# Staged finishing of the adaLN modulation vectors (transpose plus row sum), a reordered start-up, smaller ones constants, and ScalarE squared ReLU

A Trainium2 kernel in Tile, reviewed for correctness before it was run.

## The reference

~~~python
import math
import jax, jax.numpy as jnp
from jax import lax
import numpy as np
D_MODEL = 2048
BATCH = 1
SEQ = 256
DEPTH = 2
HEAD_DIM = 128
N_HEADS_TOTAL = D_MODEL // HEAD_DIM
N_FOX = N_HEADS_TOTAL // 2
N_DIFF = N_HEADS_TOTAL - N_FOX
FOX_WIDTH = N_FOX * HEAD_DIM
DIFF_WIDTH = N_DIFF * HEAD_DIM
MIX_WIDTH = FOX_WIDTH + DIFF_WIDTH
DIFF_QK_DIM = HEAD_DIM // 2
D_FF = 4 * D_MODEL
ROPE_THETA = 500000.0
ROT_DIM = DIFF_QK_DIM // 4
BLOCK_Q = 128
ALPHA = (2.0 * DEPTH) ** 0.25
BETA = (8.0 * DEPTH) ** -0.25
LN_EPS = 1e-5
RMS_EPS = 1e-5
ADA_SCALE = 0.5
_SIZES = [FOX_WIDTH, FOX_WIDTH, FOX_WIDTH, N_FOX, DIFF_WIDTH, DIFF_WIDTH, DIFF_WIDTH]
IN_COLS = sum(_SIZES)
_SPLITS = [int(v) for v in np.cumsum(_SIZES)[:-1]]
kernel_name = "hybrid_fox_diffattn_deepnorm_adaln"
def _layernorm(x, g, b):
    xf = x.astype(jnp.float32)
    mu = jnp.mean(xf, axis=-1, keepdims=True)
    var = jnp.mean(jnp.square(xf - mu), axis=-1, keepdims=True)
    y = (xf - mu) * lax.rsqrt(var + LN_EPS) * g.astype(jnp.float32) + b.astype(jnp.float32)
    return y.astype(x.dtype)
def _rope(x, cos, sin):
    half = ROT_DIM // 2
    c = cos[:, :, None, None, :]
    s = sin[:, :, None, None, :]
    x1 = x[..., :half]
    x2 = x[..., half:ROT_DIM]
    return jnp.concatenate([x1 * c - x2 * s, x2 * c + x1 * s, x[..., ROT_DIM:]], axis=-1)
def _lambda_init(layer_idx):
    return 0.8 - 0.6 * math.exp(-0.3 * layer_idx)
def _mixer(h, cos, sin, w_in, b_f, lq1, lk1, lq2, lk2, subln_g, w_o, lam_init):
    B, S, _ = h.shape
    f32 = jnp.float32
    proj = (h @ w_in).astype(f32)
    fq, fk, fv, ff, dq, dk, dv = jnp.split(proj, _SPLITS, axis=-1)
    fq = fq.reshape(B, S, N_FOX, HEAD_DIM)
    fk = fk.reshape(B, S, N_FOX, HEAD_DIM)
    fv = fv.reshape(B, S, N_FOX, HEAD_DIM)
    log_f = jax.nn.log_sigmoid(ff + b_f.astype(f32))
    fcum = jnp.cumsum(log_f, axis=1).transpose(0, 2, 1)
    dq = _rope(dq.reshape(B, S, N_DIFF, 2, DIFF_QK_DIM), cos, sin)
    dk = _rope(dk.reshape(B, S, N_DIFF, 2, DIFF_QK_DIM), cos, sin)
    dv = dv.reshape(B, S, N_DIFF, HEAD_DIM)
    lam = (jnp.exp(jnp.sum(lq1.astype(f32) * lk1.astype(f32)))
           - jnp.exp(jnp.sum(lq2.astype(f32) * lk2.astype(f32))) + lam_init)
    fox_scale = HEAD_DIM ** -0.5
    diff_scale = DIFF_QK_DIM ** -0.5
    key_pos = jnp.arange(S)
    def block(i):
        start = i * BLOCK_Q
        q_pos = start + jnp.arange(BLOCK_Q)
        causal = key_pos[None, :] <= q_pos[:, None]
        fq_b = lax.dynamic_slice_in_dim(fq, start, BLOCK_Q, axis=1)
        fc_b = lax.dynamic_slice_in_dim(fcum, start, BLOCK_Q, axis=2)
        s1 = (jnp.einsum('bqhd,bkhd->bhqk', fq_b, fk) * fox_scale
              + fc_b[:, :, :, None] - fcum[:, :, None, :])
        p1 = jax.nn.softmax(jnp.where(causal, s1, -jnp.inf), axis=-1)
        fox_o = jnp.einsum('bhqk,bkhd->bqhd', p1, fv)
        dq_b = lax.dynamic_slice_in_dim(dq, start, BLOCK_Q, axis=1)
        s2 = jnp.einsum('bqhcd,bkhcd->bhcqk', dq_b, dk) * diff_scale
        p2 = jax.nn.softmax(jnp.where(causal, s2, -jnp.inf), axis=-1)
        a = p2[:, :, 0] - lam * p2[:, :, 1]
        diff_o = jnp.einsum('bhqk,bkhd->bqhd', a, dv)
        return fox_o, diff_o
    fox_o, diff_o = lax.map(block, jnp.arange(S // BLOCK_Q))
    fox_o = jnp.moveaxis(fox_o, 0, 1).reshape(B, S, FOX_WIDTH)
    diff_o = jnp.moveaxis(diff_o, 0, 1).reshape(B, S, N_DIFF, HEAD_DIM)
    diff_o = diff_o * lax.rsqrt(jnp.mean(jnp.square(diff_o), axis=-1, keepdims=True) + RMS_EPS)
    diff_o = (diff_o * subln_g.astype(f32) * (1.0 - lam_init)).reshape(B, S, DIFF_WIDTH)
    mixed = jnp.concatenate([fox_o, diff_o], axis=-1).astype(h.dtype)
    return mixed @ w_o
def _mlp(h, w_up, w_down):
    return jnp.square(jax.nn.relu(h @ w_up)) @ w_down
def setup_inputs(seed: int = 0) -> dict:
    key = jax.random.key(seed)
    ks = jax.random.split(key, 20)
    f32 = jnp.float32
    x = jax.random.normal(ks[0], (BATCH, SEQ, D_MODEL), f32)
    c = jax.random.normal(ks[1], (BATCH, D_MODEL), f32)
    positions = jnp.broadcast_to(jnp.arange(SEQ, dtype=jnp.int32)[None, :], (BATCH, SEQ))
    w_ada = jax.random.normal(ks[2], (DEPTH, D_MODEL, 6 * D_MODEL), f32) * (ADA_SCALE * D_MODEL ** -0.5)
    b_ada = jax.random.normal(ks[3], (DEPTH, 6 * D_MODEL), f32) * 0.02
    col_scale = jnp.concatenate([
        jnp.ones((2 * FOX_WIDTH,), f32), jnp.full((FOX_WIDTH,), BETA, f32),
        jnp.ones((N_FOX + 2 * DIFF_WIDTH,), f32), jnp.full((DIFF_WIDTH,), BETA, f32)])
    w_in = jax.random.normal(ks[4], (DEPTH, D_MODEL, IN_COLS), f32) * (D_MODEL ** -0.5) * col_scale
    b_f = 2.0 + 0.5 * jax.random.normal(ks[5], (DEPTH, N_FOX), f32)
    lambda_q1 = jax.random.normal(ks[6], (DEPTH, DIFF_QK_DIM), f32) * 0.1
    lambda_k1 = jax.random.normal(ks[7], (DEPTH, DIFF_QK_DIM), f32) * 0.1
    lambda_q2 = jax.random.normal(ks[8], (DEPTH, DIFF_QK_DIM), f32) * 0.1
    lambda_k2 = jax.random.normal(ks[9], (DEPTH, DIFF_QK_DIM), f32) * 0.1
    subln_g = 1.0 + 0.02 * jax.random.normal(ks[10], (DEPTH, HEAD_DIM), f32)
    w_o = jax.random.normal(ks[11], (DEPTH, MIX_WIDTH, D_MODEL), f32) * (MIX_WIDTH ** -0.5) * BETA
    ln1_g = 1.0 + 0.02 * jax.random.normal(ks[12], (DEPTH, D_MODEL), f32)
    ln1_b = 0.02 * jax.random.normal(ks[13], (DEPTH, D_MODEL), f32)
    w_up = jax.random.normal(ks[14], (DEPTH, D_MODEL, D_FF), f32) * (D_MODEL ** -0.5)
    w_down = jax.random.normal(ks[15], (DEPTH, D_FF, D_MODEL), f32) * (D_FF ** -0.5) * BETA
    ln2_g = 1.0 + 0.02 * jax.random.normal(ks[16], (DEPTH, D_MODEL), f32)
    ln2_b = 0.02 * jax.random.normal(ks[17], (DEPTH, D_MODEL), f32)
    return {"x": x, "c": c, "positions": positions, "w_ada": w_ada, "b_ada": b_ada,
            "w_in": w_in, "b_f": b_f, "lambda_q1": lambda_q1, "lambda_k1": lambda_k1,
            "lambda_q2": lambda_q2, "lambda_k2": lambda_k2, "subln_g": subln_g,
            "w_o": w_o, "ln1_g": ln1_g, "ln1_b": ln1_b, "w_up": w_up, "w_down": w_down,
            "ln2_g": ln2_g, "ln2_b": ln2_b}
def reference(x, c, positions, w_ada, b_ada, w_in, b_f, lambda_q1, lambda_k1,
              lambda_q2, lambda_k2, subln_g, w_o, ln1_g, ln1_b, w_up, w_down,
              ln2_g, ln2_b):
    inv_freq = ROPE_THETA ** (-jnp.arange(0, ROT_DIM, 2, dtype=jnp.float32) / ROT_DIM)
    ang = positions.astype(jnp.float32)[:, :, None] * inv_freq
    cos, sin = jnp.cos(ang), jnp.sin(ang)
    c_act = jax.nn.silu(c)
    for l in range(DEPTH):
        mod = c_act @ w_ada[l] + b_ada[l]
        sh_a, sc_a, g_a, sh_m, sc_m, g_m = jnp.split(mod[:, None, :], 6, axis=-1)
        h = x * (1.0 + sc_a) + sh_a
        y = _mixer(h, cos, sin, w_in[l], b_f[l], lambda_q1[l], lambda_k1[l],
                   lambda_q2[l], lambda_k2[l], subln_g[l], w_o[l], _lambda_init(l))
        x = _layernorm(ALPHA * x + (1.0 + g_a) * y, ln1_g[l], ln1_b[l])
        h = x * (1.0 + sc_m) + sh_m
        y = _mlp(h, w_up[l], w_down[l])
        x = _layernorm(ALPHA * x + (1.0 + g_m) * y, ln2_g[l], ln2_b[l])
    return x
_drawn_inputs = setup_inputs
def setup_inputs(seed=0):
    import zlib
    import numpy as np
    out = dict(_drawn_inputs(seed))
    spreads = {}
    factors = {'b_f': 198.592,
     'lambda_q1': 39.584,
     'lambda_k1': 4.29,
     'lambda_q2': 7.972,
     'lambda_k2': 4.619,
     'subln_g': 8.0}
    for name, (base, spread) in spreads.items():
        noise = np.random.default_rng([zlib.crc32(name.encode()), seed]).standard_normal(out[name].shape)
        drawn = base * np.exp(spread * noise) if base else spread * noise
        out[name] = __import__('jax').numpy.asarray(drawn.astype(out[name].dtype))
    for name, factor in factors.items():
        out[name] = (out[name] * factor).astype(out[name].dtype)
    return out
~~~

## The kernel before

This version passed the check below.

Parts that the change does not touch are left out, as marked.

~~~python
import math
from contextlib import ExitStack
import numpy as np
import concourse.bass as bass
import concourse.tile as tile
from concourse import mybir
from concourse.masks import make_identity
from concourse._compat import with_exitstack
F32 = mybir.dt.float32
F32R = mybir.dt.float32r
I32 = mybir.dt.int32
AF = mybir.ActivationFunctionType
ALU = mybir.AluOpType
PSUM = bass.MemoryType.PSUM
P = 128
D = 2048
S = 256
NT = S // P
KT = D // P
DEPTH = 2
HD = 128
NF = 8
ND = 8
FW = NF * HD
DFF = 4 * D
GRP = 2048
ROT = 16
HALF = ROT // 2
THETA = 500000.0
ALPHA = (2.0 * DEPTH) ** 0.25
LN_EPS = 1e-5
RMS_EPS = 1e-5
BIG = 1e30
CW = 512
OFF_FQ, OFF_FK, OFF_FV = 0, FW, 2 * FW
OFF_FF = 3 * FW
OFF_DQ = OFF_FF + NF
OFF_DK = OFF_DQ + FW
OFF_DV = OFF_DK + FW
RAW_BUFS = 7
W_BUFS = 3
G_BUFS = 10
E1_BUFS = 8
E2_BUFS = 5
PASSES = [(0, 4), (4, 8), (8, 12), (12, 16)]
SKIP = 2
AHEAD = 10
TAIL = (8, 12)
OTAIL = 8
HOLDS = {(0, 3): 6, (1, 0): 12, (1, 3): 12}
LEAD = 8
WAIT = ((50, 0), (40, 40))
GAP = 2
PREP = 3
FSTART = 3
STEP = ((2, 2), (2, 2))
RATES = ((0.8, 0.8, 1.0, 0.6, 1.2), (1.1, 0.53, 0.64, 0.25))
def lambda_init(layer):
    return 0.8 - 0.6 * math.exp(-0.3 * layer)
def short(v, bits):
    m, e = math.frexp(v)
    return math.ldexp(float(round(m * 2**bits)), e - bits)
@with_exitstack
def decoder(ctx: ExitStack, tc: tile.TileContext, x, c, positions, w_ada, b_ada, w_in, b_f,
            lambda_q1, lambda_k1, lambda_q2, lambda_k2, subln_g, w_o, ln1_g, ln1_b, w_up, w_down,
            ln2_g, ln2_b, out):
    nc = tc.nc
    const = ctx.enter_context(tc.tile_pool(name="const", bufs=1))
    big = ctx.enter_context(tc.tile_pool(name="big", bufs=1))
    wp = ctx.enter_context(tc.tile_pool(name="wp", bufs=1))
    gp = ctx.enter_context(tc.tile_pool(name="gp", bufs=1))
    sm = ctx.enter_context(tc.tile_pool(name="sm", bufs=2))
    psum = ctx.enter_context(tc.tile_pool(name="psum", bufs=4, space=PSUM))
    def bank():
        return psum.tile([P, 512], F32, tag="bank", name="bank", bufs=4)
    def mm():
        return psum.tile([P, 512], F32, tag="mm", name="mm", bufs=4)
    def g4(shape, name, dtype=F32):
        return gp.tile(shape, dtype, tag="g4", name=name, bufs=G_BUFS)
    def e1(shape, name, dtype=F32):
        return sm.tile(shape, dtype, tag="e1", name=name, bufs=E1_BUFS)
    def e2(shape, name):
        return sm.tile(shape, F32, tag="e2", name=name, bufs=E2_BUFS)
    crow = e1([KT, P], "crow")
    nc.sync.dma_start(crow, c.rearrange("b (a p) -> (b a) p", p=P))
    ident = const.tile([P, P], F32, name="ident")
    make_identity(nc, ident)
    pc = bank()
    nc.tensor.transpose(pc[:, 0:KT], crow, ident[0:KT, 0:KT])
    cact = const.tile([P, KT], F32, name="cact")
    nc.scalar.activation(cact, pc[:, 0:KT], AF.Silu)
    xacc = big.tile([P, NT, D], F32, name="xacc")
    ones = const.tile([P, P], F32, name="ones")
    nc.vector.memset(ones, 1.0)
    ones_r = const.tile([P, P], F32R, name="ones_r")
    nc.vector.tensor_copy(ones_r, ones)
    badaT = []
    def bias_T(l):
        r1 = e1([96, P], "r1")
        nc.sync.dma_start(r1, b_ada[l].rearrange("(a p) -> a p", p=P))
        pv = bank()
        nc.tensor.transpose(pv[:, 0:96], r1, ident[0:96, 0:96])
        bT = const.tile([P, 96], F32, name=f"badaT{l}")
        nc.vector.tensor_copy(bT, pv[:, 0:96])
        badaT.append(bT)
    def split_w(raw, a, b, into=None):
        if into is None:
            wh = wp.tile([P, a, b], F32R, tag="wh", name="wh", bufs=W_BUFS)
            wl = wp.tile([P, a, b], F32R, tag="wl", name="wl", bufs=W_BUFS)
        else:
            wh, wl = into
# ... lines 112 to 114 left out
    def wload(src, a, b, into=None):
        raw = wp.tile([P, a, b], F32, tag="raw", name="raw", bufs=RAW_BUFS)
        nc.sync.dma_start(raw, src)
        return split_w(raw, a, b, into)
    def ada_add(acc, raw, kt, fresh):
        k = cact[:, kt:kt + 1]
        if fresh:
            nc.vector.tensor_scalar(acc, raw, k, None, ALU.mult)
        else:
            nc.vector.scalar_tensor_tensor(acc, raw, k, acc, ALU.mult, ALU.add)
    def ada_T(l, vec, kt0):
        acc = gp.tile([P, 2, CW], F32, tag="acc", name="acc", bufs=1)
        for kt in range(KT):
            raw = wp.tile([P, 2, CW], F32, tag="raw", name="rawa", bufs=RAW_BUFS)
            rows = w_ada[l, kt * P:(kt + 1) * P, :].rearrange("p (v n) -> p v n", n=D)
            nc.sync.dma_start(raw, rows[:, vec:vec + 2, kt0 * P:kt0 * P + CW])
            ada_add(acc, raw, kt, kt == 0)
            if kt < KT - 1:
                yield 1
        def finish():
            ps = bank()
            for f in range(8):
                nc.tensor.matmul(ps[:, f:f + 1], lhsT=acc[:, f // 4, (f % 4) * P:(f % 4 + 1) * P],
                                 rhs=ones[:, 0:1], start=True, stop=True)
            for i in range(2):
                s0 = (vec + i) * KT + kt0
                nc.vector.scalar_tensor_tensor(modT[l, vec + i][:, kt0:kt0 + 4], ps[:, 4 * i:4 * i + 4], float(i),
                                               badaT[l][:, s0:s0 + 4], ALU.add, ALU.add)
        pending[(l, vec, kt0)] = finish
        yield 1
    def ada_G(l, vec):
        gates[l, vec] = []
        for half in range(2):
            c0 = vec * D + half * 1024
            acc = gp.tile([P, 1024], F32, tag="acc", name="acc", bufs=1)
            nc.gpsimd.memset(acc, 0.0)
            nc.sync.dma_start(acc[0:1, :], b_ada[l:l + 1, c0:c0 + 1024])
            for kt in range(KT):
                raw = wp.tile([P, 1024], F32, tag="raw", name="rawa", bufs=RAW_BUFS)
                nc.sync.dma_start(raw, w_ada[l, kt * P:(kt + 1) * P, c0:c0 + 1024])
                ada_add(acc, raw, kt, False)
                if kt < KT - 1:
                    yield 1
            hi, lo = split_w(acc.unsqueeze(1), 1, 1024)
            g = g4([P, 1024], f"gate{l}_{vec}_{half}")
            gates[l, vec].append(g)
            def finish(g=g, hi=hi, lo=lo):
                for q in range(2):
                    qs = slice(q * CW, (q + 1) * CW)
                    ps = bank()
                    nc.tensor.matmul(ps, lhsT=ones_r, rhs=hi[:, 0, qs], start=True, stop=False)
                    nc.tensor.matmul(ps, lhsT=ones_r, rhs=lo[:, 0, qs], start=False, stop=True)
                    nc.scalar.activation(g[:, qs], ps, AF.Identity, bias=ones[:, 0:1])
            pending[(l, vec, "gate", half)] = finish
            yield 1
    modT = {}
    gates = {}
    ready = set()
    pending = {}
    side = []
    rate = [0.0, 0.0]
    later = []
    hold = [0]
    nop = lambda: None
    def want_mod(l, vec, kts=range(0, KT, 4)):
        for v in (vec, vec + 1):
            if (l, v) not in modT:
                modT[l, v] = const.tile([P, KT], F32, name=f"mod{l}_{v}")
        return [ada_T(l, vec, kt0) for kt0 in kts]
    def side_rate(per_block):
        rate[0] = per_block
    def settle(*keys):
        for k in keys or list(pending):
            if k in pending:
                pending.pop(k)()
                ready.add(k)
    def side_pop():
        settle()
        try:
            return next(side[0])
        except StopIteration:
            side.pop(0)
            return 0
    def side_step():
        rate[1] += rate[0]
        while rate[1] >= 1.0 and side:
            rate[1] -= side_pop()
        if not side:
            rate[1] = 0.0
    def side_flush():
        while side:
            side_pop()
        settle()
    def gate_part(key, half):
        side_until(key + ("gate", half))
        return gates[key][half]
    def side_until(*keys):
        while True:
            settle(*keys)
            if all(k in ready for k in keys):
                break
            side_pop()
    tasks = []
    count = [0]
    def spawn(gen, after=0):
        tasks.append([count[0] + after, gen])
    def run_tasks(now=None):
        for t in list(tasks):
            if t[0] <= count[0] or now:
                try:
                    t[0] = count[0] + next(t[1])
                except StopIteration:
                    tasks.remove(t)
    def finish_tasks():
        while tasks:
            run_tasks(True)
    def block(src, a, b, into=None, quiet=False):
        count[0] += 1
        run_tasks()
        settle()
        if hold[0] > 0:
            hold[0] -= 1
        elif not quiet:
            side_step()
        if later:
            later.pop(0)()
        return wload(src, a, b, into)
    def mm3(o, hi, lo, wh, wl, start, stop):
        nc.tensor.matmul(o, lhsT=hi, rhs=wh, start=start, stop=False)
        nc.tensor.matmul(o, lhsT=hi, rhs=wl, start=False, stop=False)
        nc.tensor.matmul(o, lhsT=lo, rhs=wh, start=False, stop=stop)
    def proj(po, lhs, wrows, c0, kt0, kt1, first=True, last=True):
        for kb in range(kt0, kt1, 2):
            wh, wl = block(wrows(kb, 2, c0, CW), 2, CW)
            need_h(kb + AHEAD)
            for j in range(2):
                kt = kb + j
                for t in range(NT):
                    mm3(po[t], lhs(kt, 0, t), lhs(kt, 1, t), wh[:, j, :], wl[:, j, :],
                        first and kt == kt0, last and kt == kt1 - 1)
    def proj_T(po, hT, wrows, c0, kt0, kt1, first=True, last=True):
        for kb in range(kt0, kt1, 2):
            wh, wl = block(wrows(kb, 2, c0, CW), 2, CW)
            need_h(kb + AHEAD)
            for j in range(2):
                kt = kb + j
                for f in range(4):
                    cs = slice(f * P, (f + 1) * P)
                    o = po[f // 2][:, (f % 2) * S:(f % 2 + 1) * S]
                    nc.tensor.matmul(o, lhsT=wh[:, j, cs], rhs=hT[:, kt, 0, :],
                                     start=first and kt == kt0 and f % 2 == 0, stop=False)
                    nc.tensor.matmul(o, lhsT=wh[:, j, cs], rhs=hT[:, kt, 1, :], start=False, stop=False)
                    nc.tensor.matmul(o, lhsT=wl[:, j, cs], rhs=hT[:, kt, 0, :], start=False,
                                     stop=last and kt == kt1 - 1 and f % 2 == 1)
    def proj_tail(po, lhs, wrows, c0, kt0, kt1, done):
        room = big.tile([P, 4, 2, 2, CW], F32R, tag="hT", name="room")
        ws = []
        for i, kb in enumerate(range(kt0, kt1, 2)):
            ws.append(block(wrows(kb, 2, c0, CW), 2, CW, (room[:, i, 0], room[:, i, 1]) if i < 4 else None))
        for t in range(NT):
            for kt in range(kt0, kt1):
# ... lines 276 to 281 left out
            return w[kb * P:(kb + a) * P, c0:c0 + n].rearrange("(a p) n -> p a n", p=P)
        return f
    mask = const.tile([P, 2, P], F32, name="mask")
    tri = const.tile([P, 2, P], F32, name="tri")
    sel = const.tile([P, NF], F32, name="sel")
    FL = const.tile([P, S], F32R, name="FL")
    FG = const.tile([P, S], F32, name="FG")
    rowc = const.tile([4 * NF, 5], F32, name="rowc")
    mhalf = const.tile([P, 2], F32, name="mhalf")
    sinT = const.tile([P, NT, HALF], F32, name="sinT")
    cosT = const.tile([P, NT, HALF], F32, name="cosT")
    neglam = const.tile([P, DEPTH], F32, name="neglam")
    subg = const.tile([P, DEPTH], F32, name="subg")
    bfb = const.tile([P, DEPTH, NF], F32, name="bfb")
    lnT = const.tile([P, 4, DEPTH, KT], F32, name="lnT")
    def constants():
        nc.gpsimd.memset(mhalf, -0.5)
        nc.gpsimd.memset(mask, 0.0)
        nc.gpsimd.affine_select(out=mask[:, 1, :], in_=mask[:, 1, :], compare_op=ALU.is_ge, fill=BIG,
                                base=0, pattern=[[-1, P]], channel_multiplier=1)
        nc.gpsimd.memset(tri, 1.0)
        nc.gpsimd.affine_select(out=tri[:, 0, :], in_=tri[:, 0, :], compare_op=ALU.is_ge, fill=0.0,
                                base=0, pattern=[[1, P]], channel_multiplier=-1)
        nc.gpsimd.memset(sel, 0.0)
        nc.gpsimd.memset(FL.bitcast(F32), 0.0)
        nc.gpsimd.memset(FG, 0.0)
        for i in range(4):
            nc.gpsimd.affine_select(out=sel, in_=sel, compare_op=ALU.not_equal, fill=1.0, base=-NF * i,
                                    pattern=[[-1, NF]], channel_multiplier=1)
        nc.gpsimd.memset(rowc, 1.0)
        for i in range(4):
            for base, sign in ((-NF * i, 1), (NF * (i + 1) - 1, -1)):
                nc.gpsimd.affine_select(out=rowc[:, i:i + 1], in_=rowc[:, i:i + 1], compare_op=ALU.is_ge,
                                        fill=0.0, base=base, pattern=[[0, 1]], channel_multiplier=sign)
        nc.gpsimd.affine_select(out=rowc[:, 4:5], in_=rowc[:, 4:5], compare_op=ALU.is_ge, fill=0.0,
                                base=-2 * NF, pattern=[[0, 1]], channel_multiplier=1)
        pos_i = const.tile([P, NT], I32, name="pos_i")
        nc.sync.dma_start(pos_i, positions[0].rearrange("(t p) -> p t", p=P))
        yield
        bias_T(0)
        yield
        pos_f = const.tile([P, NT], F32, name="pos_f")
        nc.vector.tensor_copy(pos_f, pos_i)
        inv_freq = np.float32(THETA) ** (-np.arange(0, ROT, 2, dtype=np.float32) / np.float32(ROT))
        shp = [P, NT, HALF]
        ang = const.tile(shp, F32, name="ang")
        for i in range(HALF):
            nc.vector.tensor_scalar(ang[:, :, i], pos_f, float(inv_freq[i]), None, ALU.mult)
        RND = 1.5 * 2.0**23
        turn = const.tile(shp, F32, name="turn")
        nc.vector.tensor_scalar(turn, ang, 1.0 / (2 * math.pi), None, ALU.mult)
        nc.vector.tensor_scalar(turn, turn, RND, None, ALU.add)
        nc.vector.tensor_scalar(turn, turn, -RND, None, ALU.add)
        th = const.tile(shp, F32, name="th")
        nc.vector.tensor_scalar(th, turn, RND * 2.0**11, None, ALU.add)
        nc.vector.tensor_scalar(th, th, -RND * 2.0**11, None, ALU.add)
        tl = const.tile(shp, F32, name="tl")
        nc.vector.tensor_sub(tl, turn, th)
# ... lines 340 to 342 left out
        for part, coef in ((th, c1), (tl, c1), (th, c2), (tl, c2), (turn, c3)):
            nc.vector.scalar_tensor_tensor(ang, part, -coef, ang, ALU.mult, ALU.add)
        PI_IN = 3.1415925
        nc.vector.tensor_scalar(ang, ang, PI_IN, -PI_IN, ALU.min, ALU.max)
        nc.scalar.activation(sinT, ang, AF.Sin)
        nc.scalar.activation(cosT, ang, AF.Sin, scale=0.5)
        nc.vector.tensor_mul(cosT, cosT, cosT)
        nc.vector.tensor_scalar(cosT, cosT, -2.0, 1.0, ALU.mult, ALU.add)
        r2 = e1([P, P], "r2")
        for i, v in enumerate((ln1_g, ln1_b, ln2_g, ln2_b)):
            nc.sync.dma_start(r2[i * 32:(i + 1) * 32], v.rearrange("l (a p) -> (l a) p", p=P))
            yield
        pv = bank()
        nc.tensor.transpose(pv[:, 0:P], r2, ident)
        nc.vector.tensor_copy(lnT, pv[:, 0:P].rearrange("p (v l a) -> p v l a", v=4, l=DEPTH))
        nc.sync.dma_start(bfb, b_f.rearrange("(o l) n -> o l n", o=1).broadcast_to([P, DEPTH, NF]))
        yield
        nc.sync.dma_start(subg, subln_g.rearrange("l p -> p l"))
        yield
        dots = const.tile([P, 2, DEPTH], F32, name="dots")
        for i, (a, b) in enumerate(((lambda_q1, lambda_k1), (lambda_q2, lambda_k2))):
            ta = e1([P, DEPTH, 64], "ta")
            tb = e1([P, DEPTH, 64], "tb")
            for dst, v in ((ta, a), (tb, b)):
                nc.sync.dma_start(dst, v.rearrange("(o l) n -> o l n", o=1).broadcast_to([P, DEPTH, 64]))
                yield
            nc.vector.tensor_mul(ta, ta, tb)
            nc.vector.reduce_sum(dots[:, i, :], ta, axis=mybir.AxisListType.X)
        ex = const.tile([P, 2, DEPTH], F32, name="ex")
        nc.scalar.activation(ex, dots, AF.Exp)
        nc.vector.tensor_sub(neglam, ex[:, 1, :], ex[:, 0, :])
        for l in range(DEPTH):
            nc.vector.tensor_scalar(neglam[:, l:l + 1], neglam[:, l:l + 1], -lambda_init(l), None, ALU.add)
            nc.vector.tensor_scalar(subg[:, l:l + 1], subg[:, l:l + 1], 1.0 - lambda_init(l), None, ALU.mult)
        bias_T(1)
    h_steps = [None, KT, KT]
    def need_h(upto):
        while h_steps[1] < min(upto, h_steps[2]):
            h_steps[1] = next(h_steps[0])
    turned = {}
    def turn(k2):
        pt = bank().rearrange("p (a s) -> p a s", a=2)
        for j in range(2):
            for t in range(NT):
                nc.tensor.transpose(pt[:, j, t * P:(t + 1) * P],
                                    xacc[:, t, (k2 + j) * P:(k2 + j + 1) * P], ident)
        return pt
    def make_h(hT, A, B, kt0, kt1, coef=None):
        for k2 in range(kt0, kt1, 2):
            if coef is not None and k2 % 4 == 0:
                coef(k2)
            pt = turned.pop(k2) if k2 in turned else turn(k2)
            h32 = e2([P, 2, S], "h32")
            for j in range(2):
                kt = k2 + j
                nc.scalar.activation(h32[:, j, :], pt[:, j, :], AF.Identity,
                                     bias=B[:, kt:kt + 1], scale=A[:, kt:kt + 1])
            nc.vector.tensor_copy(hT[:, k2:k2 + 2, 0, :], h32)
            nc.vector.tensor_sub(hT[:, k2:k2 + 2, 1, :], h32, hT[:, k2:k2 + 2, 0, :].bitcast(F32))
            yield k2 + 2
    def add_gated(po, key, ch, stats, last, tiles=range(NT)):
        g = gate_part(key, ch // 2)[:, (ch % 2) * CW:(ch % 2 + 1) * CW]
# ... lines 405 to 411 left out
    def row_stats(stats, t):
        mv = sm.tile([P, 2], F32, tag="mv", name="mv")
        nc.vector.bn_aggr(mv, stats[:, t])
        ve = sm.tile([P, 1], F32, tag="ve", name="ve")
        nc.vector.tensor_scalar(ve, mv[:, 1:2], LN_EPS, None, ALU.add)
        rs = sm.tile([P, 1], F32, tag="rs", name="rs")
        nc.gpsimd.tensor_tensor(rs, ve, mhalf[:, 0:1], ALU.pow)
        return mv[:, 0:1], rs
    def normalize(t, q, mean, rs):
        xs = xacc[:, t, q * CW:(q + 1) * CW]
        nc.vector.tensor_scalar(xs, xs, mean, rs, ALU.subtract, ALU.mult)
    def norm_first(stats):
        ms = row_stats(stats, 0)
        for q in range(4):
            normalize(0, q, *ms)
    def norm_h(stats, A, B, coef, key, end=KT):
        ms = [None] + [row_stats(stats, t) for t in range(1, NT)]
        hT = big.tile([P, KT, 2, S], F32R, tag="hT", name="hT")
        def steps():
            for q in range(4):
                for t in range(1, NT):
                    normalize(t, q, *ms[t])
                yield from make_h(hT, A, B, q * 4, q * 4 + 4, coef)
        h_steps[:] = [steps(), 0, end]
        hold[0] = HOLDS[key]
        need_h(AHEAD)
        return hT
    def affine_later(g, b):
        def piece(ch):
# ... lines 441 to 445 left out
            for t in range(NT):
                xs = xacc[:, t, cs]
                nc.vector.scalar_tensor_tensor(xs, xs, ALPHA, gb, ALU.mult, ALU.mult)
                nc.vector.scalar_tensor_tensor(xs, bb, ALPHA, xs, ALU.mult, ALU.add)
        pieces = [lambda ch=ch: piece(ch) for ch in range(4)]
        return pieces
    def do_later(pieces, wait=4, every=2):
        later.extend([nop] * wait)
        for p in pieces:
            later.extend([p] + [nop] * every)
# ... lines 456 to 485 left out
    def softmax_rows(ps, qt):
# ... lines 487 to 489 left out
        mn = sm.tile([P, 1], F32, tag="mn", name="mn", bufs=4)
        nc.vector.tensor_tensor_reduce(s, ps, m, 1.0, 3.0e38, ALU.add, ALU.min, mn)
        su = sm.tile([P, 1], F32, tag="su", name="su", bufs=4)
        nc.scalar.activation(s, s, AF.Exp, bias=mn, scale=-1.0, accum_out=su)
        rs = sm.tile([P, 1], F32, tag="rs4", name="rs", bufs=4)
        nc.vector.reciprocal(rs, su)
        return s, rs
    def probs_T(p0, p1):
# ... lines 498 to 501 left out
        pT = sm.tile([P, 3 * P], F32, tag="pT", name="pT", bufs=2)
# ... lines 503 to 528 left out
    def diff_head(l, h, qT, kT, V, MX):
# ... lines 530 to 554 left out
        ms = sm.tile([P, NT], F32, tag="ms", name="ms")
# ... lines 556 to 559 left out
        ri = sm.tile([P, NT], F32, tag="ri", name="ri")
# ... lines 561 to 582 left out
    def forget(l, hT):
        raw = wp.tile([P, KT, NF], F32, tag="raw", name="fraw", bufs=RAW_BUFS)
        nc.sync.dma_start(raw, w_in[l, :, OFF_FF:OFF_FF + NF].rearrange("(a p) n -> p a n", p=P))
        wf = wp.tile([P, KT, 2 * NF], F32R, tag="wh", name="wf", bufs=W_BUFS)
# ... lines 587 to 601 left out
        z = sm.tile(shp, F32, tag="fz", name="z", bufs=1)
        nc.vector.tensor_add(z, pf[:, 0:NT * NF].rearrange("p (t n) -> p t n", t=NT),
                             bfb[:, l, :].unsqueeze(1).broadcast_to(shp))
        e = sm.tile(shp, F32, tag="fe", name="e", bufs=1)
        u = sm.tile(shp, F32, tag="fu", name="u", bufs=1)
# ... lines 607 to 609 left out
        lf = sm.tile([P, NT, 4, NF], F32, tag="fl", name="lf", bufs=1)
# ... lines 611 to 617 left out
        R = 4 * NF
# ... lines 619 to 636 left out
    def mixer(l, hT, gate_key, stats, passes, done):
# ... lines 638 to 649 left out
        if len(passes) > 1:
            early = big.tile([P, 4, NT, CW], F32, tag="hm", name="early", bufs=2)
        def slot(name):
            if early is not None and name in ("dq0", "dk0", "dq1", "dk1"):
                return early[:, ("dq0", "dk0", "dq1", "dk1").index(name)]
            return g4([P, NT, CW], name)
        def chunk(name, kt0=None, kt1=None, hold=False):
            if kt0 is None:
                kt0, kt1 = (passes[-1][0] if name in part or name in held else 0), KT
            c0, scale = where[name]
            fresh = name not in held
            po = [mm() for _ in range(NT)] if fresh else held.pop(name)
            if name in ("fq0", "fk0", "fq1", "fk1"):
                proj_T(po, hT, wr, c0, kt0, kt1, fresh, not hold)
            else:
                proj(po, lhs, wr, c0, kt0, kt1, fresh, not hold)
            if hold:
                held[name] = po
                return None
            if name not in part:
                r = part[name] = slot(name)
                for t in range(NT):
                    if scale is None:
                        nc.scalar.copy(r[:, t, :], po[t])
                    else:
                        nc.scalar.mul(r[:, t, :], po[t], scale)
            else:
                r = part[name]
                for t in range(NT):
                    if scale is None:
                        nc.vector.tensor_add(r[:, t, :], po[t], r[:, t, :])
                    else:
                        nc.vector.scalar_tensor_tensor(r[:, t, :], po[t], scale, r[:, t, :], ALU.mult, ALU.add)
            return r
        held = {}
        names = [name for name, _, _ in cols[:len(cols) - SKIP]]
        for i, (kt0, kt1, before) in enumerate(passes):
            before()
            if i < len(passes) - 1:
                first = list(held)
                rest = [n for n in names if n not in held]
                tail = rest[-2:] if i < len(passes) - 2 else names[:2]
                for name in first + [n for n in rest if n not in tail] + tail:
                    chunk(name, kt0, kt1, name in tail)
        side_rate(RATES[l][0])
        V = [chunk(f"dv{i}") for i in range(2)]
        need_h(KT)
        spawn(forget(l, hT))
        def prep(raw, name, res):
            rope(raw)
            yield PREP
            res.append(heads_T(raw, name))
        def pair(g):
            qk = []
# ... lines 704 to 708 left out
        def diff_later(h, qk, V):
            yield from diff_head(l, h, *qk, V, MXd)
        def fox_later(h, qk, V, FR):
            yield from fox_head(h, *qk, V, FR[0], MXf)
        def fr_later(g, res):
            FR = g4([P, 4, S], "FR", F32R)
            nc.vector.tensor_mul(FR, FG.unsqueeze(1).broadcast_to([P, 4, S]),
                                 sel[:, g * 4:g * 4 + 4].unsqueeze(2).broadcast_to([P, 4, S]))
            res.append(FR)
            yield 0
        MXd = MXf = None
        for g in range(2):
            qk = pair(g)
            if g == 0:
                MXd = big.tile([P, 8, 2, S], F32R, tag="hm", name="MXd", bufs=2)
# ... lines 724 to 726 left out
        V = [chunk(f"fv{i}") for i in range(2)]
        for g in range(2):
            FR = []
            qk = [chunk(f"f{n}{g}").rearrange("p t (h s) -> p (t h) s", h=2) for n in ("q", "k")]
            spawn(fr_later(g, FR))
            if g == 0:
                MXf = big.tile([P, 8, 2, S], F32R, tag="hm", name="MXf", bufs=2)
# ... lines 734 to 738 left out
        wo = rows_of(w_o[l])
        def finish(ch, po, t):
            add_gated(po, gate_key, ch, stats, True, [t])
            done(t)
        for chs in ((0, 1), (2,), (3,)):
            pos = [[mm() for _ in range(NT)] for _ in chs]
            final_ch = chs == (3,)
            for kt0 in (8, 0):
                if kt0 == 0:
                    finish_tasks()
                for ch, po in zip(chs, pos):
                    end = kt0 + 8 - (OTAIL if final_ch and kt0 == 0 else 0)
                    proj(po, lhs_o, wo, ch * CW, kt0, end, kt0 == 8, kt0 == 0 and not final_ch)
            if final_ch:
                proj_tail(pos[0], lhs_o, wo, 3 * CW, 8 - OTAIL, 8, lambda t: finish(3, pos[0], t))
            else:
                for ch, po in zip(chs, pos):
                    add_gated(po, gate_key, ch, stats, True)
    def mlp(l, hT, gate_key, stats, done, halves, pieces):
        wu = rows_of(w_up[l])
        def up(c0, kt0, kt1):
            pu = [mm(), mm(), bank(), bank()]
            for kb in range(kt0, kt1, 2):
                wh, wl = block(wu(kb, 2, c0, CW), 2, CW)
# ... lines 763 to 768 left out
                                         start=kt == kt0, stop=False)
                        nc.tensor.matmul(pu[f][:, 0:S], lhsT=wl[:, j, cs], rhs=hT[:, kt, 0, :],
                                         start=False, stop=kt == kt1 - 1)
            return pu
        def up_narrow(c0, kt0, kt1):
            pu = [mm() for _ in range(2)]
            proj_T(pu, hT, wu, c0, kt0, kt1)
            return [p.rearrange("p (f s) -> p f s", f=2) for p in pu]
        def up_out(pu, Hs, fs, part=None):
            for f2 in range(0, 4, 2):
                t2 = e2([P, 2, S], "t2")
                if part is None:
                    for i in range(2):
                        nc.scalar.copy(t2[:, i, :], pu[f2 + i][:, S:2 * S])
                        nc.vector.tensor_add(t2[:, i, :], pu[f2 + i][:, 0:S], t2[:, i, :])
                    nc.vector.scalar_tensor_tensor(t2, t2, 0.0, t2, ALU.max, ALU.mult)
                else:
                    nc.vector.tensor_add(t2, pu[f2 // 2], part[:, f2:f2 + 2, :])
                    nc.scalar.activation(t2, t2, AF.Relu)
                    nc.scalar.activation(t2, t2, AF.Square)
                H = Hs[fs // 2]
                f0 = (fs % 2) * 4 + f2
                nc.scalar.copy(H[:, f0:f0 + 2, 0, :], t2)
                nc.vector.tensor_sub(H[:, f0:f0 + 2, 1, :], t2, H[:, f0:f0 + 2, 0, :].bitcast(F32))
        ysum = []
        parts = {}
        NG = DFF // GRP
        for g in range(NG):
            Hs = [big.tile([P, 8, 2, S], F32R, tag="hm", name="Hs", bufs=2) for _ in range(2)]
            sets = range(GRP // CW)
            if g == 0 and halves is not None:
                for fs in range(LEAD):
                    part = g4([P, 4, S], "part")
                    for i, p in enumerate(up_narrow(fs * CW, 0, 8)):
                        nc.scalar.copy(part[:, 2 * i:2 * i + 2, :], p)
                    parts[fs] = part
                halves()
                side_rate(RATES[l][3])
                do_later(pieces, WAIT[1][0])
            elif g == 0:
                do_later(pieces, WAIT[1][1])
            if g == NG - 1:
                for ch in range(4):
                    for t in range(NT):
                        later.extend([nop, lambda ch=ch, t=t: add_gated(
                            {t: ysum[ch][:, t, :]}, gate_key, ch, stats, False, [t]), nop])
            for fs in sets:
                c0 = g * GRP + fs * CW
                early = parts.pop(c0 // CW, None)
                up_out(up(c0, 0, KT) if early is None else up_narrow(c0, 8, KT), Hs, fs, early)
            def lhs(kt, part, t):
                return Hs[kt // 8][:, kt % 8, part, t * P:(t + 1) * P]
            wd = rows_of(w_down[l, g * GRP:(g + 1) * GRP, :])
            last = g == NG - 1
            for ch in range(4):
                po = [mm() for _ in range(NT)]
                tail = last and ch == 3
                proj(po, lhs, wd, ch * CW, 0, KT - TAIL[l] if tail else KT, True, not tail)
                if tail:
                    def finish(t):
                        add_gated(po, gate_key, ch, stats, True, [t])
                        done(t)
                    proj_tail(po, lhs, wd, ch * CW, KT - TAIL[l], KT, finish)
                elif last:
                    add_gated(po, gate_key, ch, stats, True)
                elif g == 0:
                    y = g4([P, NT, CW], "ysum")
                    for t in range(NT):
                        nc.scalar.copy(y[:, t, :], po[t])
                    ysum.append(y)
                else:
                    for t in range(NT):
                        nc.vector.tensor_add(ysum[ch][:, t, :], po[t], ysum[ch][:, t, :])
    def coeffs(l, vec, ln):
        ll, i = ln
        g, b = lnT[:, i, ll, :], lnT[:, i + 1, ll, :]
        A = sm.tile([P, KT], F32, tag="A", name="A")
        B = sm.tile([P, KT], F32, tag="B", name="B")
        def coef(k0):
            side_until((l, vec, k0))
            ks = slice(k0, k0 + 4)
            nc.vector.tensor_mul(A[:, ks], g[:, ks], modT[l, vec + 1][:, ks])
            nc.vector.tensor_mul(B[:, ks], b[:, ks], modT[l, vec + 1][:, ks])
            nc.vector.tensor_add(B[:, ks], B[:, ks], modT[l, vec][:, ks])
        return A, B, coef, (l, vec)
    def new_stats():
        return sm.tile([P, NT, 4, 6], F32, tag="stats", name="stats")
    hT = big.tile([P, KT, 2, S], F32R, tag="hT", name="hT")
    def x_rows(a, b):
        for t in range(NT):
            nc.sync.dma_start(xacc[:, t, a * P:b * P], x[0, t * P:(t + 1) * P, a * P:b * P])
        yield (b - a) / 4
    def alpha_x(t, a, b):
        nc.scalar.mul(xacc[:, t, a * P:b * P], xacc[:, t, a * P:b * P], ALPHA)
    def first_pass(i):
        a, b = PASSES[i]
        if i == 0:
            side.extend([x_rows(a, b)] + want_mod(0, 0, [a]))
            side_pop()
            for k2 in range(a, b, 2):
                turned[k2] = turn(k2)
            for _ in constants():
                side_pop()
        side_flush()
        h_steps[:] = [make_h(hT, modT[0, 1], modT[0, 0], a, b), a, b]
        need_h(a + AHEAD)
        for t in range(NT):
            later.extend([nop, nop, nop, nop, lambda t=t: alpha_x(t, a, b)])
        if i + 1 < len(PASSES):
            n = PASSES[i + 1]
            side.extend([x_rows(*n)] + want_mod(0, 0, [n[0]]))
            side_rate(4.5 * (n[1] - n[0]) / ((12 - SKIP) * (b - a) / 2))
        else:
            side.append(ada_G(0, 2))
            side.extend(want_mod(0, 3))
    for l in range(DEPTH):
        stats = new_stats()
        if l == 0:
            passes = [(a, b, lambda i=i: first_pass(i)) for i, (a, b) in enumerate(PASSES)]
        else:
            side.extend(want_mod(l, 3))
            hT = norm_h(old, *coeffs(l, 0, (l - 1, 2)))
            do_later(affine_later(ln2_g[l - 1:l], ln2_b[l - 1:l]), WAIT[0][0])
            passes = [(0, KT, nop)]
        mixer(l, hT, (l, 2), stats, passes, lambda t: norm_first(stats) if t == 0 else None)
        early_up = l == 0
        hT = norm_h(stats, *coeffs(l, 3, (l, 0)), 8 if early_up else KT)
# ... lines 896 to 899 left out
        if l + 1 < DEPTH:
            side.extend([ada_G(l, 5)] + want_mod(l + 1, 0) + [ada_G(l + 1, 2)])
            after = lambda t: norm_first(old) if t == 0 else None
        else:
            side.append(ada_G(l, 5))
            rows = []
            def after(t):
                if t == 0:
                    rows.extend(final_rows())
                final(old, t, rows)
        side_rate(RATES[l][4 if early_up else 3])
        mlp(l, hT, (l, 5), old, after, halves if early_up else None, affine_later(ln1_g[l:l + 1], ln1_b[l:l + 1]))
_INS = ["x", "c", "positions", "w_ada", "b_ada", "w_in", "b_f", "lambda_q1", "lambda_k1", "lambda_q2",
        "lambda_k2", "subln_g", "w_o", "ln1_g", "ln1_b", "w_up", "w_down", "ln2_g", "ln2_b"]
def kernel(**inputs):
# ... lines 915 to 918 left out
    for name in _INS:
        a = np.ascontiguousarray(inputs[name])
        arrays[f"in_{name}_dram"] = a
        args.append(nc.dram_tensor(f"in_{name}_dram", a.shape, mybir.dt.from_np(a.dtype),
                                   kind="ExternalInput").ap())
    args.append(nc.dram_tensor("out_0_dram", (1, S, D), F32, kind="ExternalOutput").ap())
# ... lines 925 to 929 left out
~~~

## The change

The change replaces eight one-column fp32 matmuls per modulation chunk with eight PE transposes and a VectorE row sum. That work is split into two stages, so the engines do not wait on each other: a pending finish becomes a generator whose second half is issued `LATER` blocks after the first. The first weight loads are issued ahead of the x loads, and the constant set-up is spread over the first blocks. The full fp32 `ones` tile is dropped, and squared ReLU moves to ScalarE.

~~~diff
--- before.py
+++ after.py
@@ -50,8 +50,9 @@
 HOLDS = {(0, 3): 6, (1, 0): 12, (1, 3): 12}
 LEAD = 8
 WAIT = ((50, 0), (40, 40))
 GAP = 2
+LATER = 2
 PREP = 3
 FSTART = 3
 STEP = ((2, 2), (2, 2))
 RATES = ((0.8, 0.8, 1.0, 0.6, 1.2), (1.1, 0.53, 0.64, 0.25))
@@ -89,12 +90,12 @@
     nc.tensor.transpose(pc[:, 0:KT], crow, ident[0:KT, 0:KT])
     cact = const.tile([P, KT], F32, name="cact")
     nc.scalar.activation(cact, pc[:, 0:KT], AF.Silu)
     xacc = big.tile([P, NT, D], F32, name="xacc")
-    ones = const.tile([P, P], F32, name="ones")
-    nc.vector.memset(ones, 1.0)
+    one = const.tile([P, 1], F32, name="one")
+    nc.vector.memset(one, 1.0)
     ones_r = const.tile([P, P], F32R, name="ones_r")
-    nc.vector.tensor_copy(ones_r, ones)
+    nc.vector.memset(ones_r.bitcast(F32), 1.0)
     badaT = []
     def bias_T(l):
         r1 = e1([96, P], "r1")
         nc.sync.dma_start(r1, b_ada[l].rearrange("(a p) -> a p", p=P))
@@ -131,17 +132,22 @@
             ada_add(acc, raw, kt, kt == 0)
             if kt < KT - 1:
                 yield 1
         def finish():
-            ps = bank()
-            for f in range(8):
-                nc.tensor.matmul(ps[:, f:f + 1], lhsT=acc[:, f // 4, (f % 4) * P:(f % 4 + 1) * P],
-                                 rhs=ones[:, 0:1], start=True, stop=True)
+            pss = []
             for i in range(2):
+                ps = bank()
+                for f in range(4):
+                    nc.tensor.transpose(ps[:, f * P:(f + 1) * P], acc[:, i, f * P:(f + 1) * P], ident)
+                pss.append(ps)
+            yield
+            for i, ps in enumerate(pss):
+                red = sm.tile([P, 4], F32, tag="red", name="red")
+                nc.vector.reduce_sum(red, ps.rearrange("p (f k) -> p f k", f=4), axis=mybir.AxisListType.X)
                 s0 = (vec + i) * KT + kt0
-                nc.vector.scalar_tensor_tensor(modT[l, vec + i][:, kt0:kt0 + 4], ps[:, 4 * i:4 * i + 4], float(i),
+                nc.vector.scalar_tensor_tensor(modT[l, vec + i][:, kt0:kt0 + 4], red, float(i),
                                                badaT[l][:, s0:s0 + 4], ALU.add, ALU.add)
-        pending[(l, vec, kt0)] = finish
+        pending[(l, vec, kt0)] = [0, finish()]
         yield 1
     def ada_G(l, vec):
         gates[l, vec] = []
         for half in range(2):
@@ -163,10 +169,11 @@
                     qs = slice(q * CW, (q + 1) * CW)
                     ps = bank()
                     nc.tensor.matmul(ps, lhsT=ones_r, rhs=hi[:, 0, qs], start=True, stop=False)
                     nc.tensor.matmul(ps, lhsT=ones_r, rhs=lo[:, 0, qs], start=False, stop=True)
-                    nc.scalar.activation(g[:, qs], ps, AF.Identity, bias=ones[:, 0:1])
-            pending[(l, vec, "gate", half)] = finish
+                    nc.scalar.activation(g[:, qs], ps, AF.Identity, bias=one)
+                yield
+            pending[(l, vec, "gate", half)] = [0, finish()]
             yield 1
     modT = {}
     gates = {}
     ready = set()
@@ -184,11 +191,15 @@
     def side_rate(per_block):
         rate[0] = per_block
     def settle(*keys):
         for k in keys or list(pending):
-            if k in pending:
-                pending.pop(k)()
-                ready.add(k)
+            while k in pending and (keys or pending[k][0] <= count[0]):
+                if next(pending[k][1], keys) is keys:
+                    del pending[k]
+                    ready.add(k)
+                elif not keys:
+                    pending[k][0] = count[0] + LATER
+                    break
     def side_pop():
         settle()
         try:
             return next(side[0])
@@ -293,9 +304,9 @@
     neglam = const.tile([P, DEPTH], F32, name="neglam")
     subg = const.tile([P, DEPTH], F32, name="subg")
     bfb = const.tile([P, DEPTH, NF], F32, name="bfb")
     lnT = const.tile([P, 4, DEPTH, KT], F32, name="lnT")
-    def constants():
+    def masks():
         nc.gpsimd.memset(mhalf, -0.5)
         nc.gpsimd.memset(mask, 0.0)
         nc.gpsimd.affine_select(out=mask[:, 1, :], in_=mask[:, 1, :], compare_op=ALU.is_ge, fill=BIG,
                                 base=0, pattern=[[-1, P]], channel_multiplier=1)
@@ -314,12 +325,11 @@
                 nc.gpsimd.affine_select(out=rowc[:, i:i + 1], in_=rowc[:, i:i + 1], compare_op=ALU.is_ge,
                                         fill=0.0, base=base, pattern=[[0, 1]], channel_multiplier=sign)
         nc.gpsimd.affine_select(out=rowc[:, 4:5], in_=rowc[:, 4:5], compare_op=ALU.is_ge, fill=0.0,
                                 base=-2 * NF, pattern=[[0, 1]], channel_multiplier=1)
+    def constants():
         pos_i = const.tile([P, NT], I32, name="pos_i")
         nc.sync.dma_start(pos_i, positions[0].rearrange("(t p) -> p t", p=P))
-        yield
-        bias_T(0)
         yield
         pos_f = const.tile([P, NT], F32, name="pos_f")
         nc.vector.tensor_copy(pos_f, pos_i)
         inv_freq = np.float32(THETA) ** (-np.arange(0, ROT, 2, dtype=np.float32) / np.float32(ROT))
@@ -780,13 +790,12 @@
                 if part is None:
                     for i in range(2):
                         nc.scalar.copy(t2[:, i, :], pu[f2 + i][:, S:2 * S])
                         nc.vector.tensor_add(t2[:, i, :], pu[f2 + i][:, 0:S], t2[:, i, :])
-                    nc.vector.scalar_tensor_tensor(t2, t2, 0.0, t2, ALU.max, ALU.mult)
                 else:
                     nc.vector.tensor_add(t2, pu[f2 // 2], part[:, f2:f2 + 2, :])
-                    nc.scalar.activation(t2, t2, AF.Relu)
-                    nc.scalar.activation(t2, t2, AF.Square)
+                nc.scalar.activation(t2, t2, AF.Relu)
+                nc.scalar.activation(t2, t2, AF.Square)
                 H = Hs[fs // 2]
                 f0 = (fs % 2) * 4 + f2
                 nc.scalar.copy(H[:, f0:f0 + 2, 0, :], t2)
                 nc.vector.tensor_sub(H[:, f0:f0 + 2, 1, :], t2, H[:, f0:f0 + 2, 0, :].bitcast(F32))
@@ -862,19 +871,26 @@
         nc.scalar.mul(xacc[:, t, a * P:b * P], xacc[:, t, a * P:b * P], ALPHA)
     def first_pass(i):
         a, b = PASSES[i]
         if i == 0:
-            side.extend([x_rows(a, b)] + want_mod(0, 0, [a]))
-            side_pop()
+            side.extend(want_mod(0, 0, [a]))
+            for _ in range(3):
+                side_pop()
+            for _ in x_rows(a, b):
+                pass
+            bias_T(0)
+            masks()
             for k2 in range(a, b, 2):
                 turned[k2] = turn(k2)
-            for _ in constants():
-                side_pop()
         side_flush()
         h_steps[:] = [make_h(hT, modT[0, 1], modT[0, 0], a, b), a, b]
         need_h(a + AHEAD)
         for t in range(NT):
             later.extend([nop, nop, nop, nop, lambda t=t: alpha_x(t, a, b)])
+        if i == 0:
+            rest = constants()
+            for _ in range(12):
+                later.append(lambda: next(rest, None))
         if i + 1 < len(PASSES):
             n = PASSES[i + 1]
             side.extend([x_rows(*n)] + want_mod(0, 0, [n[0]]))
             side_rate(4.5 * (n[1] - n[0]) / ((12 - SKIP) * (b - a) / 2))
~~~

## The check

The check is the build for the chip, then a run in the instruction-level simulator with its race detector on. The run must end, and the outputs must be finite and agree with the reference within bounds. The ways it can end:

A. it passes
B. a data race: two accesses to the same memory (SBUF, PSUM or DRAM) that nothing orders, a PSUM bank conflict among them
C. a semaphore race: a wait that different increments can meet, or an increment or clear that is not ordered with a wait and can change what the wait sees
D. deadlock or hang: instructions wait on each other for ever, whether the build finds the cycle, the simulator stops, or the run times out
E. NaN or inf turns up in an output or on the way
F. wrong values: finite, but they differ from the reference by more than the check allows
G. a read of memory that was never written or still holds another tile's data, or an access out of bounds
H. the build refuses the kernel: no space, an operand or instruction that the hardware rules do not allow, or a check of the builder such as low-precision accumulation
I. the chip stops the program with an error

## The review, before the run

**Most at risk: who completes a pending finish, and when.** `settle()` used to run each finish to its end. Now a call without keys runs one stage, sets `pending[k][0] = count[0] + LATER` and breaks. Only `settle(key)` drives the generator to exhaustion. Every caller that relied on a bare `settle()` to complete the work must therefore be checked.

`coef` and `gate_part` go through `side_until(...)`, which calls `settle(*keys)`, so they are safe. `side_flush` still ends in a bare `settle()`. `first_pass` relies on it, because its `make_h(hT, modT[0, 1], modT[0, 0], a, b)` passes no `coef`.

Trace of `first_pass(0)`, where no `block` has run and `count[0]` is 0:
- `side` holds one `ada_T(0, 0, 0)`, which yields 16 times. Three pops come first and `side_flush` makes the other 13. The last of these stores `pending[(0, 0, 0)] = [0, finish()]`.
- `side` still holds the exhausted generator, so `side_pop` runs again. Its `settle()` sees 0 <= 0 and emits the eight transposes. It gets `None` from `yield`, sets the due count to 2 and breaks. `next(side[0])` raises `StopIteration` and the list empties.
- The closing `settle()` tests 2 <= 0 and does nothing. The `reduce_sum` and the write of `modT[l, vec + i][:, kt0:kt0 + 4]` have not been issued.
- `need_h(a + AHEAD)` then runs `make_h` for kt 0 to 3. It emits `bias=B[:, kt:kt + 1], scale=A[:, kt:kt + 1]` on `modT[0, 0]` and `modT[0, 1]`, which no earlier instruction has written.

Tile derives dependencies from program order, so the later write becomes a write after a read and cannot supply the value. The activation reads never-written SBUF. Later passes look exposed too. At 0.9 pops per block over 20 blocks, the generator ends around block 19, stage one runs around block 20, and the due count lies past the next `side_flush`.

**`settle` mechanics.** `next(gen, keys) is keys` is sound. With no keys the default is that same empty tuple and a yield returns `None`. With keys the loop runs to exhaustion.

**PSUM banks.** A half-done `ada_T` finish holds two of four `bank` slots. At the start `turned[0]` and `turned[2]` hold the other two, and `make_h` would release them. Several pending finishes at one count could exhaust the tag, but this is a lesser worry. The gate finish evacuates before its yield and holds nothing.

**`acc`, one buffer.** Stage one reads `acc` in the `settle()` before the next generator advances, so the next `acc` tile follows its last reader in program order.

**Transposes and sum.** Four 128-column fp32 transposes fill one 2 KiB bank, in disjoint columns with nothing accumulating. `"p (f k) -> p f k"` sums over the original partitions, which matches the former matmul with ones. `red` has two buffers and both are consumed at once.

**`ones_r.bitcast(F32)` memset.** `FL.bitcast(F32)` is already filled this way. 1.0 needs no rounding. `one` is [P, 1], as the bias needs. The visible uses of `ones` are replaced.

**Start-up order.** `bias_T(0)` precedes the flush, so `badaT[0]` exists. `constants()` has 11 yields and gets 12 `next` calls from `later`. These end near block 22, before rope, the forget gate or the layer norm use them. `alpha_x` comes after the transposes of the same rows.

**Squared ReLU.** `Relu` then `Square` on `t2` equals max(t, 0)·t. The narrow path already did this.

**Least trust:** the bare `settle()` at the end of `side_flush`, with the `make_h` call in `first_pass` that depends on it. The remaining doubt is whether the fault is reported as an unwritten read, as NaN on the way, or by the builder.

A 3%, B 1%, C 1%, D 6%, E 20%, F 2%, G 60%, H 6%, I 1%

Forecast: G.

## The result

The version read memory that it had not written, or went out of bounds.

~~~text
RuntimeError: Attempt to read data for sbuf tensor mod0_0_105 (id: 28) accessed memory that's uninitialized
~~~

## The repair

A later version passed the same check. Against the failing version:

~~~diff
--- before.py
+++ after.py
@@ -185,19 +185,19 @@
     nop = lambda: None
     def want_mod(l, vec, kts=range(0, KT, 4)):
         for v in (vec, vec + 1):
             if (l, v) not in modT:
                 modT[l, v] = const.tile([P, KT], F32, name=f"mod{l}_{v}")
         return [ada_T(l, vec, kt0) for kt0 in kts]
     def side_rate(per_block):
         rate[0] = per_block
     def settle(*keys):
-        for k in keys or list(pending):
+        for k in list(keys or pending):
             while k in pending and (keys or pending[k][0] <= count[0]):
                 if next(pending[k][1], keys) is keys:
                     del pending[k]
                     ready.add(k)
                 elif not keys:
                     pending[k][0] = count[0] + LATER
                     break
     def side_pop():
         settle()
@@ -209,19 +209,19 @@
     def side_step():
         rate[1] += rate[0]
         while rate[1] >= 1.0 and side:
             rate[1] -= side_pop()
         if not side:
             rate[1] = 0.0
     def side_flush():
         while side:
             side_pop()
-        settle()
+        settle(*pending)
     def gate_part(key, half):
         side_until(key + ("gate", half))
         return gates[key][half]
     def side_until(*keys):
         while True:
             settle(*keys)
             if all(k in ready for k in keys):
                 break
             side_pop()
~~~

## Which parts matter

Each of these was run through the same check:

- only the part of the repair at lines 194 to 194 (from `for k in keys or list(pending):`) of the failing version: read memory that it had not written, or went out of bounds, as before
- only the part of the repair at lines 218 to 218 (from `settle()`) of the failing version: passed the check

## Why

The fault lies in what a bare `settle()` promises. Before the change it ran `pending.pop(k)()`, so every pending finish was emitted whole. After it, a call without keys emits the first stage, sets `pending[k][0] = count[0] + LATER` and breaks; the second stage then needs a later bare call at or past that count, or a call with keys. Only a call with keys runs a fresh generator to its end at once. `side_flush` still closed with a bare `settle()`, and `first_pass` still used it as "everything is finished".

The order of events in `first_pass(0)`:
1. `mixer` calls `before()` before any chunk of that pass, and only `block` raises `count[0]`. So `count[0]` is 0.
2. `side` holds one `ada_T` for `(0, 0, 0)`, with 16 yields: 15 inside the loop and one at the end. Three pops come first. The thirteenth pop in `side_flush` stores `pending[(0, 0, 0)] = [0, finish()]`.
3. `side` is not yet empty, so one more `side_pop` runs. Its `settle()` finds 0 <= 0, emits the eight transposes and stops at the bare `yield`. The due count becomes 0 + 2 = 2. The exhausted generator is then removed.
4. The closing `settle()` asks whether 2 <= 0 and does nothing. The `reduce_sum` and the `scalar_tensor_tensor` into `modT[l, vec + i][:, kt0:kt0 + 4]` are not emitted.
5. `need_h(a + AHEAD)` runs `make_h` up to kt 4. No `coef` is passed, so nothing settles the key. Its activations take `bias=B[:, kt:kt + 1]` from `modT[0, 0]` and their scale from `modT[0, 1]`.

The tile named `f"mod{l}_{v}"` for layer 0, vector 0 is `mod0_0`, the bias operand. That matches "sbuf tensor mod0_0_105" in the message. Dependencies follow the order in which the code is traced, so the write emitted blocks later counts as a write after a read and cannot feed this one.

The repair that acts is `settle(*pending)` in `side_flush`. The keys are not empty, so the due count is ignored and each generator runs until `next(pending[k][1], keys) is keys`. Both stages are then emitted before `make_h`, and the dependency is an ordinary read after write. This part alone passed the check. It is a cure: the right values are written before they are used. The repair gives up the delay only for what is pending at a flush.

The other edit, `for k in list(keys or pending):`, does nothing here. `keys` is already a tuple, separate from the dictionary, and `list(pending)` was already a copy, so both spellings walk the same keys. Alone it failed as before.

The other edits of the change (PE transposes and row sum, smaller ones constants, start-up order, squared ReLU) all remain in the version that passed.

Some things stay open. The run stopped at its first bad read, so it does not show whether the later passes would have failed too. The arithmetic says the second pass would: 17 units of side work at 0.9 per block end at block 19, stage one comes at block 20, and the due count 22 lies past the flush at count 20 (not run). The message does not name the instruction or the column.

## On a chip

Yes, it would do harm: the first four k-tiles of `h` would be computed with whatever bytes SBUF held as scale and bias, so the output would be wrong, most likely with no error. This rests on the code and on the Trainium skill's page "ScalarE: Activation LUTs", by which an ACTIVATE computes `func(scale * in + bias)`; what unwritten SBUF holds on a chip is not shown.

## The review in hindsight

The review named the cause and the letter. The deciding step was to sort the callers of `settle()` by whether they pass keys. It cleared `coef` and `gate_part`, which go through `side_until(...)`, and then asked what `first_pass` relies on. The trace with numbers settled it: "The closing `settle()` tests 2 <= 0 and does nothing."

It also noticed that `make_h` is called there without `coef`, which removes the only other path that could have finished the key before the read. It placed the read on `modT[0, 0]` and `modT[0, 1]`, and the message names the first of these.

One sentence was loose: a bare `settle()` at or past the due count also ends the generator. No flaw bears on the outcome. Its claim about later passes was put with care, and no run tested it. Its 20% for E was a doubt about how the simulator reports such a read, not about the fault. The PSUM bank worry was rightly ranked lower: the repaired version keeps the same two-bank finish and passes.

## What to carry to other kernels

When a helper that used to complete work becomes one that advances it by a stage, list every caller and ask whether it needs completion or only progress. A flush or barrier needs completion, and a due time counted in blocks cannot elapse while no block is issued. Under Tile a consumer traced before its producer gets no dependency on it, so trace the first use with the actual counter values, start-up included.
